# A change to a kernel

A Trainium2 kernel in raw Bass. Each change is traced through the code before it is run; then its result is given, and at the end why.

## The inputs

From the reference program:

~~~python
D_MODEL = 1024
BATCH = 1
SEQ = 1024
DEPTH = 1
GRID_W = 64
HEAD_DIM = 64
D_MIX = D_MODEL
A_HEADS = 8
A_KV_HEADS = 2
B_HEADS = 8
A_WIDTH = A_HEADS * HEAD_DIM
A_KV_WIDTH = A_KV_HEADS * HEAD_DIM
B_WIDTH = B_HEADS * HEAD_DIM
SPLITS = (A_WIDTH, A_KV_WIDTH, A_KV_WIDTH, A_WIDTH, B_WIDTH, B_WIDTH, B_WIDTH, B_WIDTH)
D_IN = sum(SPLITS)
Q_BLOCK = 128
AXIS_DIM = HEAD_DIM // 2
ROPE_PAIRS = AXIS_DIM // 2
ROPE_THETA = 10000.0
NA_KH = 8
NA_KW = 16
NA_COL_BLOCK = 16
NA_BAND = NA_COL_BLOCK + NA_KW
EPS = 1e-6
A_HEAD_DIM = 64
A_WIDTH_2 = A_HEADS * A_HEAD_DIM
DECAY_LORA = 64
ICLR_LORA = 64
DECAY_SCALE = 0.6065306597
GN_EPS = 64e-5
QK_NOPE_DIM = 64
QK_ROPE_DIM = 32
V_HEAD_DIM = 64
Q_LORA_RANK = 256
KV_LORA_RANK = 128
B_WIDTH_2 = B_HEADS * V_HEAD_DIM
NORM_EPS = 1e-6
N_BRANCHES = 2
SHIFT_COLS = 3 * A_WIDTH_2 + DECAY_LORA + ICLR_LORA
IN_COLS = SHIFT_COLS + A_WIDTH_2 + Q_LORA_RANK + KV_LORA_RANK + QK_ROPE_DIM + B_WIDTH_2 + N_BRANCHES * D_MODEL
def setup_inputs(seed=0):
    out = dict(first_inputs(seed))
    for name, value in second_inputs(seed + 1).items():
        if name != "x":
            out[name + "_2"] = value
    return out
def setup_inputs(seed=0):
    import zlib
    import numpy as np
    out = dict(_drawn_inputs(seed))
    spreads = {}
    factors = {'norm_gain': 8.0,
     'q_norm_a': 8.0,
     'k_norm_a': 8.0,
     'na_rpb': 8.0,
     'b_gate_2': 8.0,
     'k_k_2': 49.144,
     'gn_bias_2': 58.593,
     'g_q_2': 8.0,
     'g_kv_2': 7.947,
     'w0_2': 3.376,
     'w_decay_up_2': 6.012,
     'w_iclr_up_2': 2.888,
     'k_a_2': 8.0,
     'gn_gain_2': 8.0}
    for name, (base, spread) in spreads.items():
        noise = np.random.default_rng([zlib.crc32(name.encode()), seed]).standard_normal(out[name].shape)
        drawn = base * np.exp(spread * noise) if base else spread * noise
        out[name] = __import__('jax').numpy.asarray(drawn.astype(out[name].dtype))
    for name, factor in factors.items():
        out[name] = (out[name] * factor).astype(out[name].dtype)
    return out
~~~

## The kernel

This version passes the check below. Parts that the changes do not touch are left out, as marked.

~~~python
from contextlib import ExitStack
import numpy as np
import concourse.bass as bass
from concourse import mybir
F = mybir.dt.float32
R = mybir.dt.float32r
I32 = mybir.dt.int32
ALU = mybir.AluOpType
ACT = mybir.ActivationFunctionType
X = mybir.AxisListType.X
KB = 1024
T = 1024
D = 1024
NT = 8
NEG = -1.0e30
DECAY = 0.6065306597
C_ID, C_CAUS, C_BLK, C_BLKM, C_COL = 0, 128, 256, 384, 512
# ... lines 18 to 65 left out
    def __init__(self, sem, engine=None, step=1):
        self.sem, self.engine, self.step, self.n, self.at = sem, engine, step, 0, {}
    def up(self, key):
        self.n += self.step
        self.mark(key)
        if self.engine is not None:
            self.engine.last = (self.sem, self.n)
        return self.step
# ... lines 74 to 94 left out
        self.engine, self.seen = engine, {}
    def wait_ge(self, sem, value):
        if Event.tables_known and value and self.seen.get(id(sem), 0) < value:
            self.seen[id(sem)] = value
            self.engine.wait_ge(sem, value)
# ... lines 100 to 103 left out
def tile128(i):
    return slice(128 * i, 128 * i + 128)
def half512(half):
    return slice(512 * half, 512 * half + 512)
def build(nc, a, out):
    ctx = ExitStack()
    with ctx:
        EVENTS = []
        def event(name, engine=None, step=1):
# ... lines 113 to 118 left out
        def sb(shape, dt, offset):
            count[0] += 1
            return nc.alloc_sbuf_tensor_at(f"t{count[0]}", shape, dt, offset=BASE + offset)
        PE, ACTE, DVE, POOL = Engine(), Engine(), Engine(), Engine()
        EVERY = (PE, ACTE, DVE, POOL)
        ps_all = ctx.enter_context(nc.psum_tensor("ps", [128, 4096], F))
        banks = [ps_all[:, 512 * i:512 * (i + 1)] for i in range(8)]
        ALL = tuple(range(8))
        HIGH = tuple(range(6))
        where = {}
        def psum(key):
            return banks[where.get(key, 0)]
        RA, RW, RC, RS, W0 = 0, 64 * KB, 104 * KB, 108 * KB, 114 * KB
# ... lines 132 to 142 left out
        NMX = sb([128, 16], F, RS + 4096)
        RSM = sb([128, 16], F, RS + 4160)
        RIN = sb([128, 16], F, RS + 4224)
# ... lines 146 to 211 left out
        slots = [Slot(n) for n in range(2)]
        OB = sb([128, 8, 512], F, W0)
        CN = sb([128, 8, 416], F, W0 + 16 * KB)
        RT = sb([128, 2, 8, 2, 16], F, W0 + 29 * KB)
        CTH = sb([128, 3, T], R, W0 + 31 * KB)
        CTL = sb([128, 3, T], R, W0 + 43 * KB)
        VN = sb([128, 8, 512], F, W0 + 55 * KB)
# ... lines 219 to 224 stand in the diff
        KTM = sb([96, 8, T], F, RA + 32 * KB)
        YBH = sb([128, 4, T], R, W0 + 16 * KB)
        YBL = sb([128, 4, T], R, W0 + 32 * KB)
        ZT = sb([128, T], F, W0 + 48 * KB)
        YAH = sb([128, 4, T], R, W0 + 48 * KB)
        YAL = sb([128, 4, T], R, W0 + 64 * KB)
        GA = [sb([128, T], F, W0 + (80 + 4 * i) * KB) for i in range(2)]
# ... lines 232 to 237 left out
        def cst(col, n):
            return CST[:, col:col + n]
        ident = cst(C_ID, 128)
        def mask(col, n):
            return bc(cst(col, 64), 1, n)
# ... lines 243 to 277 left out
        UKV = len(wplan)
# ... lines 279 to 300 left out
        d_fg, d_rst, d_lw, d_cn, d_zt, d_gp = (landing(n) for n in ("fg", "rst", "lw", "cn", "zt", "gp"))
# ... lines 302 to 309 left out
        dense_mm, tile_tr, vec_tr, head_tr, score_mm, prob_tr, value_mm, out_mm = by(
            PE, "dense_mm", "tile_tr", "vec_tr", "head_tr", "score_mm", "prob_tr", "value_mm", "out_mm")
        prep_mm, turn_tr, gram_mm, inv_mm, plan_mm, chain_mm, norm_mm, lat_tr = by(
            PE, "prep_mm", "turn_tr", "gram_mm", "inv_mm", "plan_mm", "chain_mm", "norm_mm", "lat_tr")
        w_hi, square, tile_hi, qkv_out, rope_sq, gate_a, split_hi, head_q, prob, prob_hi, value_hi, value_t = by(
            ACTE, "w_hi", "square", "tile_hi", "qkv_out", "rope_sq", "gate_a", "split_hi", "head_q", "prob", "prob_hi", "value_hi", "value_t")
        qk_hi, v_out, g_out, g_silu, dense_out, prep_a, inv_a, plan_a, norm_a, lat_a, merge_a = by(
            ACTE, "qk_hi", "v_out", "g_out", "g_silu", "dense_out", "prep_a", "inv_a", "plan_a", "norm_a", "lat_a", "merge_a")
        w_lo_v, norm_v, tile_lo, rope_v, gain_v, split_lo, head_k, top, prob_lo, attn_v, pos_v, vec_v, value_lo = by(
            DVE, "w_lo_v", "norm_v", "tile_lo", "rope_v", "gain_v", "split_lo", "head_k", "top", "prob_lo", "attn_v", "pos_v", "vec_v", "value_lo")
        qk_lo, mixed_v, resid_v, prep_v, gram_v, inv_v, plan_v, chain_v, norm2_v, lat_v, merge_v = by(
# ... lines 321 to 324 left out
        class Weights:
# ... lines 326 to 328 left out
            def fetch_next(self):
                n = self.ready + (self.coming is not None)
                if n < len(wplan) and self.coming is None:
                    if self.fetch:
                        self.fetch(n)
                    self.coming = [n, 0]
            def split(self, rest):
                if self.coming is None:
                    return
                n, m = self.coming
                for p in range(m, wlast(n) + 1 if rest and not n else m + 1):
                    if self.part:
                        self.part(n, p)
                self.coming[1] = p + 1
                if p == wlast(n):
                    self.coming, self.ready = None, self.ready + 1
                elif rest:
                    self.split(True)
            def enter(self):
                self.b += 1
                if self.ready <= self.b:
                    self.fetch_next()
                    self.split(True)
                self.fetch_next()
                self.ticks = [0, 0]
            def tick(self, products):
                self.ticks[0] += products
                while self.coming is not None and self.coming[0] <= self.b + (2 if self.b == OUT1 + 1 else 1) and self.ticks[0] >= 20 + 9 * self.ticks[1]:
                    self.ticks[1] += 1
                    self.split(False)
                    if self.b in EARLY:
                        self.fetch_next()
            def leave(self, *others):
                for b in (*others, self.b):
                    if self.left:
                        self.left(b)
                if self.ready == self.b + 1:
                    self.split(True)
        HEADS = ((512, 2), (0, 4), (256, 4))
        A_ITEMS = [(kv, h, i) for kv in range(2) for i in range(NT) for h in range(4)]
# ... lines 369 to 374 stand in the diff
        class Pairs:
            def __init__(self, z0, items, tiles):
                self.z0, self.items, self.tiles = z0, items, [list(tiles(item)) for item in items]
            def __len__(self):
                return len(self.items)
            def halves(self, n):
                return range((len(self.tiles[n]) + 3) // 4)
            def place(self, n, half):
                at = self.tiles[n][0] - min(self.tiles[n - n % 2][0], self.tiles[n - n % 2 + 1][0])
                return at + 4 * half, at + min(4 * half + 4, len(self.tiles[n]))
            def products(self, p):
                a, b = self.tiles[2 * p], self.tiles[2 * p + 1]
# ... lines 387 to 391 left out
        PAIRS_A = Pairs(0, A_ITEMS, lambda item: range(8))
# ... lines 393 to 466 left out
        def pe_program(e, w):
            held = [[] for _ in range(8)]
            rot = [0]
            def bank_at(key, b, *emptied):
                for ev, k in held[b]:
                    w.wait_ge(*ev[k])
                held[b] = list(emptied)
                where[key] = b
                return banks[b]
            def bank(key, choice, *emptied):
                rot[0] += 1
                return bank_at(key, choice[rot[0] % len(choice)], *emptied)
# ... lines 479 to 487 left out
            def product(dst, lefts, rights, key, ready=None):
                n = len(lefts)
                for k in range(n):
                    (lh, ll), (rh, rl) = lefts[k], rights[k]
                    if ready:
                        ready(k)
                    e.matmul(dst, lh, rh, start=k == 0, stop=False)
                    e.matmul(dst, lh, rl, start=False, stop=False)
                    m = e.matmul(dst, ll, rh, start=False, stop=k == n - 1)
                m.then_inc(dense_mm.sem, dense_mm.up(key))
# ... lines 498 to 553 left out
            def paired(P, scores, values, pbuf, tbuf, otbuf, between=None):
                def turn(n):
# ... lines 556 to 562 left out
                def value(p):
                    z = P.z0 + 2 * p
                    ob = bank_at(("ot", z), 6, (value_t, z))
# ... lines 566 to 572 left out
                def outputs(p):
                    z = P.z0 + 2 * p
                    ob = bank_at(("o", z), 7, (attn_v, (z + 1, "out")))
# ... lines 576 to 593 left out
            def attention(z0, items, nk, scores, values, tbuf, between=None, outs=(6, 7)):
                n_items = len(items)
                def turn(n):
                    z = z0 + n
                    w.wait_ge(*prob[z])
                    pbuf, pt = tbuf
                    p = pbuf[z % len(pbuf)]
                    for half in range(2):
                        ks = range(4 * half, min(4 * half + 4, len(nk(items[n]))))
                        if not ks:
                            continue
                        ps = bank_at(("t", z, half), 4 + half, ((prob_lo, prob_hi)[half], (z, half)))
                        for k in ks:
                            wd = nk(items[n])[k]
                            m = e.transpose(ps[0:wd, tile128(k % 4)], p[:, 128 * k:128 * k + wd], ident)
                        m.then_inc(prob_tr.sem, prob_tr.up((z, half)))
                def value(n):
                    z = z0 + n
                    widths = nk(items[n])
                    ob = bank_at(("o", z), outs[z % 2], (attn_v, (z, "out")))
                    w.wait_ge(*prob_lo[z, 0])
                    if len(widths) > 4:
                        w.wait_ge(*prob_hi[z, 1])
                    pt = tbuf[1][z % len(tbuf[1])]
                    for k, wd in enumerate(widths):
                        m = e.matmul(ob[:, 0:64], pt[0:wd, tile128(k)], values(items[n], k)[0:wd], start=k == 0, stop=k == len(widths) - 1)
                    m.then_inc(value_mm.sem, value_mm.up(z))
                for n in range(n_items + 2):
                    if n < n_items:
                        z = z0 + n
                        for b in (2 * (z % 2), 2 * (z % 2) + 1):
                            bank_at(("s", z), b, *scores_read(z))
                        scores(items[n], ps_all[:, 1024 * (z % 2):1024 * (z % 2) + 1024], z)
                    if 1 <= n <= n_items:
                        turn(n - 1)
                    if n >= 2:
                        value(n - 2)
                    if between:
                        between(n)
# ... lines 633 to 665 left out
            for hh in range(2):
# ... lines 667 to 694 left out
                for inner in range(2):
                    def scores(item, ps, z):
                        _, h, i, inner = item
                        wd, k0, _ = window(i, inner)
                        for what in "qk":
                            w.wait_ge(*qk_hi[what, hh, 1, 1])
                            w.wait_ge(*qk_lo[what, hh, 1, 1])
                        pr, c = slice(64 * (h % 2), 64 * (h % 2) + 64), h // 2
                        for s in range(0, wd, 512):
                            ks = slice(k0 + s, k0 + s + min(512, wd - s))
                            o = ps[:, s:s + min(512, wd - s)]
                            e.matmul(o, QH[pr, c, tile128(i)], KH[pr, c, ks], start=True, stop=False)
                            e.matmul(o, QL[pr, c, tile128(i)], KH[pr, c, ks], start=False, stop=False)
                            m = e.matmul(o, QH[pr, c, tile128(i)], KL[pr, c, ks], start=False, stop=True)
                        m.then_inc(score_mm.sem, score_mm.up(z))
                    def values(item, k):
# ... lines 711 to 781 left out
            def unit(il, u):
# ... lines 783 to 826 left out
                def turn(name, src, *ready):
# ... lines 828 to 935 left out
                yb = bank_at((u, "yb"), 3 * n + 2, (chain_v, (u, "y")))
# ... lines 937 to 958 left out
                m = e.matmul(ps[:, 0:TU], cst(C_BLKM, 128), S.YT[:, :], start=True, stop=True)
# ... lines 960 to 976 left out
            for k in range(3):
                for g in range(2):
                    il.fill(1.3)
                    key = (k, g)
                    ps = bank(("ct", k, g), HIGH, (lat_a, ("ct", k, g)), (lat_v, ("ct", k, g)))
                    w.wait_ge(*lat_v["cn", 4 * g + 3])
                    for i in range(4):
                        m = e.transpose(ps[:, tile128(i)], CN[:, 4 * g + i, tile128(k)], ident)
                    m.then_inc(lat_tr.sem, lat_tr.up(("ct", k, g)))
            il.rest()
# ... lines 987 to 1002 stand in the diff
                for i in range(4):
                    m = e.transpose(ps[0:32, tile128(i)], CN[:, 4 * half + i, 384:416], ident)
                m.then_inc(lat_tr.sem, lat_tr.up(("kr", half)))
            def turn_queries(i):
                for g in range(2):
                    ps = bank(("qt", i, g), ALL, ((lat_v, lat_a)[g], ("qt", i, g)))
                    w.wait_ge(*lat_v["rot", i])
                    for h in range(4):
                        m = e.transpose(ps[0:96, tile128(h)], QN[i % 2][:, 96 * (4 * g + h):96 * (4 * g + h) + 96], ident)
                    m.then_inc(lat_tr.sem, lat_tr.up(("qt", i, g)))
            hi, lo = enter()
            for i in range(NT):
                for g in range(2):
                    ps = bank(("qn", i, g), ALL, (lat_a, ("qn", i, g)))
                    w.wait_ge(*lat_a["ct", 1, i // 4])
                    w.wait_ge(*lat_v["ct", 1, i // 4])
                    product(ps[:, 0:384], [(CTH[:, k, tile128(i)], CTL[:, k, tile128(i)]) for k in range(2)],
                            [(hi[:, k, 384 * g:384 * g + 384], lo[:, k, 384 * g:384 * g + 384]) for k in range(2)], ("qn", i, g))
# ... lines 1021 to 1030 stand in the diff
                w.wait_ge(*lat_a["km", 3, 1])
# ... lines 1032 to 1057 stand in the diff
                acts = ((YAH, YAL), (YBH, YBL))[br]
                for c in range(2):
                    for half in range(2):
                        key = ("mg", x, c, half)
                        ps = bank(key, ALL, (merge_v, (x, c, half, "gate")))
                        def ready(k):
                            if br:
                                w.wait_ge(*lat_a["yb", k, half])
                                w.wait_ge(*lat_p["yb", k, half])
# ... lines 1067 to 1072 left out
            for n in range(4):
                hi, lo = enter()
                for i in range(NT):
                    ps = bank(("wo", n, i), ALL, (merge_a, ("wo", n, i)))
# ... lines 1077 to 1081 left out
        def act_program(e, w):
            def part(b, p):
                o = slice(512 * p, min(512 * p + 512, wsize(b)))
                w.wait_ge(*d_w[b])
                if wbefore(b) is not None:
                    w.wait_ge(*dense_mm["block", wbefore(b)])
                if wslot(b) == 2:
                    for q in EVERY:
                        w.wait_ge(*q["attention b", 1])
                e.activation(WHI[wslot(b)][:, o], WST[:, o], ACT.Copy).then_inc(w_hi.sem, w_hi.up((b, p)))
            wt = Weights(part=part)
            def tile_part(phase, i, g):
                key = (phase, i, g)
                w.wait_ge(*tile_tr[key])
                e.activation(AH[:, 4 * g:4 * g + 4, tile128(i)], psum(key).rearrange("p (k c) -> p k c", c=128), ACT.Copy).then_inc(
# ... lines 1097 to 1168 left out
            def attention(z0, items, width, bufs, between=None):
                pbuf, tbuf = bufs
                n_items = len(items)
                biased = 64 <= z0 < 128
                for n in range(n_items + 2):
                    if n < n_items:
                        z, wd = z0 + n, width(items[n])
                        p = pbuf[z % len(pbuf)][:, 0:wd]
                        w.wait_ge(*top[z])
                        if n >= len(pbuf) and not biased:
                            w.wait_ge(*prob_tr[z - len(pbuf), (width(items[n - len(pbuf)]) - 1) // 512])
                        src = p if biased else ps_all[:, 1024 * (z % 2):1024 * (z % 2) + wd]
                        e.activation(p, src, ACT.Exp, bias=NMX[:, z % 16:z % 16 + 1], scale=1.0, accum_out=RSM[:, z % 16:z % 16 + 1]).then_inc(
                            prob.sem, prob.up(z))
                    if 1 <= n <= n_items and width(items[n - 1]) > 512:
                        z, wd = z0 + n - 1, width(items[n - 1])
                        w.wait_ge(*prob_tr[z, 1])
                        if n - 1 >= len(tbuf) and not biased:
                            w.wait_ge(*value_mm[z - len(tbuf)])
                        rows, cols = (64, 128) if wd == 576 else (128, wd - 512)
                        e.activation(tbuf[z % len(tbuf)][0:rows, 512:512 + cols], psum(("t", z, 1))[0:rows, 0:cols], ACT.Copy).then_inc(
                            prob_hi.sem, prob_hi.up((z, 1)))
                    if between:
                        between(n)
            def paired(P, pbuf, tbuf, otbuf, between=None):
                for n in range(-1, len(P) + 2):
# ... lines 1195 to 1203 left out
                    if n + 1 < len(P):
                        z, wd = P.z0 + n + 1, 128 * len(P.tiles[n + 1])
# ... lines 1206 to 1208 left out
                        e.activation(pbuf[z % 2][:, 0:wd], ps_all[:, 1024 * (z % 2):1024 * (z % 2) + wd], ACT.Exp, bias=NMX[:, z % 16:z % 16 + 1],
                                     scale=1.0, accum_out=RSM[:, z % 16:z % 16 + 1]).then_inc(prob.sem, prob.up(z))
# ... lines 1211 to 1317 left out
            def dense(il):
                for what, key, k in dense_walk(il, wt):
                    if what == "pause":
                        yield
                    elif what == "out":
# ... lines 1323 to 1328 left out
                        if key[0] == "c":
                            wd = (256, 160)[key[1]]
# ... lines 1331 to 1334 left out
            def unit(il, u):
# ... lines 1336 to 1369 left out
                def turn(name):
# ... lines 1371 to 1374 left out
                        e.activation(ZA_[:, MP:2 * MP, 0:64], pv[:, :, 64:128], ACT.Copy).then_inc(prep_a.sem, prep_a.up((u, "turn", "a")))
# ... lines 1376 to 1455 left out
            for t, dst in enumerate(TAB[1:3]):
                il.fill(3)
                w.wait_ge(*lat_v["angle", t])
                e.activation(dst[:, :, :], dst[:, :, :], ACT.Sin).then_inc(lat_a.sem, lat_a.up(("sin", t)))
            w.wait_ge(*d_cn["all"])
            for i in range(NT):
                il.fill(0.9)
                w.wait_ge(*ACTE.last)
                e.activation(JK3[:, :], CN[:, i, 0:256], ACT.Square, accum_out=STAT[:, 64 + 2 * i:65 + 2 * i]).then_inc(lat_a.sem, lat_a.up(("sq", i, 0)))
                w.wait_ge(*ACTE.last)
                e.activation(JK3[:, 0:128], CN[:, i, 256:384], ACT.Square, accum_out=STAT[:, 65 + 2 * i:66 + 2 * i]).then_inc(lat_a.sem, lat_a.up(("sq", i, 1)))
            for i in range(NT):
                il.fill(0.9)
            for k in range(3):
                for g in range(2):
                    il.fill(1.3)
                    w.wait_ge(*lat_tr["ct", k, g])
                    w.wait_ge(*vec_v["vec"])
                    e.activation(CTH[:, k, half512(g)], psum(("ct", k, g)), ACT.Identity, scale=vec("g_q", k) if k < 2 else vec("g_kv")).then_inc(
                        lat_a.sem, lat_a.up(("ct", k, g)))
            il.rest()
            ACTE.end("latent ready")
# ... lines 1478 to 1494 stand in the diff
                    lat_a.sem, lat_a.up(("qt", i, 1)))
# ... lines 1496 to 1502 stand in the diff
                    e.activation(QN[i % 2][:, 384 * g:384 * g + 384], psum(("qn", i, g))[:, 0:384], ACT.Copy, scale=96.0 ** -0.5).then_inc(
                        lat_a.sem, lat_a.up(("qn", i, g)))
# ... lines 1505 to 1529 stand in the diff
            w.wait_ge(*vec_v["vec"])
            for x, (br, n) in enumerate(MERGES):
                wt.enter()
                for c in range(2):
                    u = 2 * x + c
                    ct = 2 * n + c
                    w.wait_ge(*d_ga[u % 2][u])
                    e.activation(GA[u % 2][:, :], GA[u % 2][:, :], ACT.Sigmoid, bias=vec("b_gate", 8 * br + ct)).then_inc(merge_a.sem, merge_a.up(("gate", u)))
                    if x < 2:
                        j = 2 * x + c
                        w.wait_ge(*d_ya[j]["in"])
                        e.activation(YAH[:, j, :], YAL[:, j, :].bitcast(F), ACT.Copy).then_inc(merge_a.sem, merge_a.up(("ya", j)))
                    for half in range(2):
                        wt.tick(12)
                        if br == 0:
                            w.wait_ge(*merge_v[x, c, half, "sum"])
                            e.activation(AH[:, ct, half512(half)], M2[half][:, :], ACT.Copy).then_inc(merge_a.sem, merge_a.up(("m", ct, half)))
# ... lines 1547 to 1550 left out
            for n in range(4):
                wt.enter()
                for i in range(NT):
                    wt.tick(12)
                    w.wait_ge(*dense_mm["wo", n, i])
                    e.activation(OT[:, i, 256 * n:256 * n + 256], psum(("wo", n, i))[:, 0:256], ACT.Copy).then_inc(merge_a.sem, merge_a.up(("wo", n, i)))
# ... lines 1557 to 1560 left out
        def dve_program(e, w):
# ... lines 1562 to 1567 left out
            def mean_square(phase, i, c0):
                w.wait_ge(*square[phase, i])
                e.tensor_scalar(STAT[:, c0 + 8 + i:c0 + 9 + i], STAT[:, c0 + i:c0 + i + 1], 1.0 / D, 1e-6, ALU.mult, ALU.add).then_inc(
# ... lines 1571 to 1593 left out
                                X, ALU.add).then_inc(rope_v.sem, rope_v.up(("sum", (i, n))))
# ... lines 1595 to 1597 left out
            def rope(i, n):
                c0, heads = HEADS[n]
                wd, z = 64 * heads, i % 2
# ... lines 1601 to 1617 left out
            def rope_end(i, n):
                c0, heads = HEADS[n]
                wd, z = 64 * heads, i % 2
# ... lines 1621 to 1683 left out
            def attention(z0, items, width, bufs, stat, out_of, between=None):
                pbuf, tbuf = bufs
                n_items = len(items)
                biased = 64 <= z0 < 128
                for n in range(n_items + 2):
                    if n < n_items:
                        stat(items[n], z0 + n, n)
                    if 1 <= n <= n_items:
                        z, wd = z0 + n - 1, min(512, width(items[n - 1]))
                        w.wait_ge(*prob_tr[z, 0])
                        if n - 1 >= len(tbuf) and not biased:
                            w.wait_ge(*value_mm[z - len(tbuf)])
                        e.tensor_copy(tbuf[z % len(tbuf)][:, 0:wd], psum(("t", z, 0))[:, 0:wd]).then_inc(prob_lo.sem, prob_lo.up((z, 0)))
                    if n >= 2:
                        z = z0 + n - 2
                        c = slice(z % 16, z % 16 + 1)
                        w.wait_ge(*prob[z])
                        e.reciprocal(RIN[:, c], RSM[:, c]).then_inc(attn_v.sem, attn_v.up((z, "sum")))
                        w.wait_ge(*value_mm[z])
                        w.wait_ge(*attn_v[z, "sum"])
                        o, gate = out_of(items[n - 2])
                        if gate is None:
                            e.tensor_scalar(o, psum(("o", z))[:, 0:64], RIN[:, c], None, ALU.mult).then_inc(attn_v.sem, attn_v.up((z, "out")))
                        else:
                            w.wait_ge(*gate)
                            e.scalar_tensor_tensor(out=o, in0=psum(("o", z))[:, 0:64], scalar=RIN[:, c], in1=o, op0=ALU.mult, op1=ALU.mult).then_inc(
                                attn_v.sem, attn_v.up((z, "out")))
                    if between:
                        between(n)
            def maximum(src, z):
                e.tensor_reduce(NMX[:, z % 16:z % 16 + 1], src, X, ALU.max, negate=True).then_inc(top.sem, top.up(z))
# ... lines 1715 to 1730 left out
                        e.reciprocal(RIN[:, c:c + 2], RSM[:, c:c + 2]).then_inc(attn_v.sem, attn_v.up((z, "sum")))
# ... lines 1732 to 1786 left out
            for hh in range(2):
# ... lines 1788 to 1813 left out
                            mixed_v.sem, mixed_v.up(("gated", i)))
# ... lines 1815 to 1819 left out
                for inner in range(2):
                    z0 = FIRST_Z["b", hh, inner]
                    def biased_row(item, z, n):
                        _, h, i, inner = item
                        wd, _, j0 = window(i, inner)
# ... lines 1825 to 1970 left out
                e.tensor_tensor(BK[:, :, 0, :], ch3(TM[:, :]), ch3(E3[:, :]), ALU.mult).then_inc(*did("b0"))
# ... lines 1972 to 2065 left out
                e.tensor_tensor(YT[:, :], psum((u, "yb"))[:, 0:TU], S.YL[:, :, :].rearrange("p c t -> p (c t)"), ALU.add).then_inc(
                    chain_v.sem, chain_v.up((u, "y")))
# ... lines 2068 to 2086 left out
                e.tensor_tensor(YT[:, :], YT[:, :], ZAT[:, :], ALU.mult).then_inc(*normal("gated"))
# ... lines 2088 to 2105 left out
            def latent(key):
                return lat_v.sem, lat_v.up(key)
# ... lines 2108 to 2116 left out
            for t, (dst, turn_, add) in enumerate(((sinT, 0.0, 0.0), (cosT, 0.25, float(np.pi / 2)))):
# ... lines 2118 to 2129 left out
                e.scalar_tensor_tensor(out=f2(dst), in0=f2(yy), scalar=-c3, in1=f2(dst), op0=ALU.mult, op1=ALU.add).then_inc(*latent(("c3", t)))
                w.wait_ge(*lat_v["c3", t])
                e.tensor_scalar(dst, dst, add, None, ALU.add).then_inc(*latent(("added", t)))
                w.wait_ge(*lat_v["added", t])
# ... lines 2134 to 2136 left out
            w.wait_ge(*lat_a["sq", 7, 1])
            s_in = STAT[:, 64:80].rearrange("p (i s) -> p s i", s=2)
            s_ms = STAT[:, 80:96].rearrange("p (i s) -> p s i", s=2)
            for s, width in ((0, 256), (1, 128)):
                e.tensor_scalar(s_ms[:, s, :], s_in[:, s, :], 1.0 / width, 1e-6, ALU.mult, ALU.add).then_inc(*latent(("ms", s)))
# ... lines 2142 to 2147 left out
            def rotate(x4, cos, sin, key):
# ... lines 2149 to 2152 left out
                w.wait_ge(*lat_v[key, "sin1"])
                e.tensor_tensor(x4[:, :, 0, :], RA_[:, :, 0, :], RB_[:, :, 0, :], ALU.subtract).then_inc(*latent((key, "first")))
                e.tensor_tensor(x4[:, :, 1, :], RA_[:, :, 1, :], RB_[:, :, 1, :], ALU.add).then_inc(*latent(key))
            w.wait_ge(*lat_a["sin", 1])
            rotate(CN[:, :, 384:416].rearrange("p i (f c) -> p i f c", f=2), cosT, sinT, "kp")
            for k in range(3):
                for g in range(2):
                    il.fill(1.3)
                    w.wait_ge(*lat_a["ct", k, g])
                    e.scalar_tensor_tensor(out=CTL[:, k, half512(g)], in0=psum(("ct", k, g)), scalar=vec("g_q", k) if k < 2 else vec("g_kv"),
                                           in1=CTH[:, k, half512(g)].bitcast(F), op0=ALU.mult, op1=ALU.subtract).then_inc(*latent(("ct", k, g)))
            il.rest()
            DVE.end("latent ready")
            for q in EVERY:
                w.wait_ge(*q["latent ready"])
            wt.enter()
            for j in range(4):
# ... lines 2170 to 2176 stand in the diff
            def turn_queries(i):
                w.wait_ge(*lat_tr["qt", i, 0])
                e.tensor_copy(QTM[:, 0:4, tile128(i)], psum(("qt", i, 0))[0:96, :].rearrange("p (h c) -> p h c", c=128)).then_inc(*latent(("qt", i, 0)))
            wt.enter()
            for i in range(NT):
                pe4 = QN[i % 2][:, :].rearrange("p (h c) -> p h c", c=96)[:, :, 64:96].rearrange("p h (f c) -> p h f c", f=2)
                w.wait_ge(*lat_a["qn", i, 1])
                rotate(pe4, bc(cosT[:, i, :], 1, 8), bc(sinT[:, i, :], 1, 8), ("rot", i))
# ... lines 2185 to 2214 stand in the diff
            def merged(key):
                return merge_v.sem, merge_v.up(key)
            for x, (br, n) in enumerate(MERGES):
                wt.enter()
                for c in range(2):
                    u, ct, g = 2 * x + c, 2 * n + c, 2 * (n % 2) + c
                    z = u % 2
# ... lines 2222 to 2225 left out
                    for half in range(2):
                        hs = half512(half)
                        w.wait_ge(*dense_mm["mg", x, c, half])
# ... lines 2229 to 2233 left out
                        else:
                            if (n, c) != (0, 0):
                                w.wait_ge(*merge_a["m", ct - 1, half])
                                w.wait_ge(*merge_v["m", ct - 1, half])
                            e.tensor_tensor(M2[half][:, :], psum(("mg", x, c, half)), GA[z][:, hs], ALU.mult).then_inc(*merged((x, c, half, "gate")))
                            w.wait_ge(*merge_v[x, c, half, "gate"])
                            e.tensor_tensor(M2[half][:, :], M2[half][:, :], MG[:, g, hs], ALU.add).then_inc(*merged((x, c, half, "sum")))
                            w.wait_ge(*merge_a["m", ct, half])
                            e.tensor_tensor(AL[:, ct, hs], M2[half][:, :], AH[:, ct, hs].bitcast(F), ALU.subtract).then_inc(*merged(("m", ct, half)))
# ... lines 2243 to 2257 left out
        def pool_program(e, w):
# ... lines 2259 to 2475 left out
            w.wait_ge(*lat_v["ms", 1])
            power(STAT[:, 96:112], STAT[:, 80:96], 16, "latent")
            for i in range(NT):
                il.fill(0.9)
            for _ in range(6):
                il.fill(1.3)
            il.rest()
            POOL.end("latent ready")
# ... lines 2484 to 2504 stand in the diff
                for half in range(2):
                    w.wait_ge(*lat_a["yb", k, half])
                    e.tensor_tensor(YBL[:, k, half512(half)], ZT[:, half512(half)], YBH[:, k, half512(half)].bitcast(F), ALU.subtract).then_inc(
                        lat_p.sem, lat_p.up(("yb", k, half)))
            POOL.end("latent")
            for q in EVERY:
                w.wait_ge(*q["latent"])
            for x in range(len(MERGES)):
                wt.enter()
                for _ in range(4):
                    wt.tick(12)
                wt.leave()
            POOL.end("merged")
            for n in range(4):
                wt.enter()
                for i in range(NT):
                    wt.tick(12)
# ... lines 2522 to 2524 left out
        def sp_program(e, w):
# ... lines 2526 to 2618 left out
            def dense(il):
                for what, key, k in dense_walk(il, wt):
                    if what == "pause":
                        yield
                    elif what == "store":
                        st, ld = STG[stage_of(key)], d_stage[stage_of(key)]
                        if key[0] == "c":
                            _, x, g = key
                            wd = (256, 160)[x]
# ... lines 2628 to 2649 left out
            def unit(il, u):
# ... lines 2651 to 2677 left out
                w.wait_ge(*norm2_v[u, "gated"])
# ... lines 2679 to 2707 left out
                il.fill(0.9)
            for _ in range(6):
                il.fill(1.3)
            il.rest()
            for m in range(3):
                d_stage[m].mark("all")
# ... lines 2714 to 2728 stand in the diff
                w.wait_ge(*stored("b", k))
                if k:
                    w.wait_ge(*lat_a["yb", k - 1, 1])
                    w.wait_ge(*lat_p["yb", k - 1, 1])
                e.dma_start(ZT[:, :], zb_d[k]).then_inc(d_zt.sem, d_zt.up(k))
            for q in EVERY:
                w.wait_ge(*q["latent"])
# ... lines 2736 to 2746 left out
            for x in range(len(MERGES)):
                wt.enter()
                for c in range(2):
                    for _ in range(2):
                        wt.tick(12)
# ... lines 2752 to 2812 left out
~~~

## The check

Each version is built for the chip and then run in the instruction-level simulator with its race detector on. The run must end, and the outputs must be finite and agree with the reference within bounds. A version can fail by a data race, a semaphore race, a deadlock, NaN or inf, wrong values, a read of memory that it has not written, or a refusal by the build. The simulator fills memory that was never written with NaN and refuses most reads of bytes that still belong to an earlier tile.

## Change 1, to the kernel above

~~~diff
--- before.py
+++ after.py
@@ -219,6 +219,8 @@
         QN = [sb([128, 768], F, W0 + (71 + 3 * i) * KB) for i in range(2)]
         PM = [sb([128, T], F, W0 + (77 + 4 * i) * KB) for i in range(2)]
         PTM = [sb([128, T], F, W0 + (85 + 4 * i) * KB) for i in range(2)]
+        PMS = [sb([128, 512], F, W0 + (71 + 2 * i) * KB) for i in range(2)]
+        PTMS = [sb([128, 512], F, W0 + o * KB) for o in (75, 52)]
         TAB = [sb([128, 8, 16], F, W0 + 77 * KB + 512 * i) for i in range(5)]
         JK3 = sb([128, 256], F, W0 + 85 * KB)
         QTM = sb([96, 8, T], F, RA)
@@ -369,6 +371,11 @@
         B_ITEMS = {(hh, inner): [(hh, h, i, inner) for h in range(4) for i in ((2, 3, 4, 5) if inner else (0, 1, 6, 7))]
                    for hh in range(2) for inner in range(2)}
         M_ITEMS = [(h, i) for h in range(8) for i in (7, 0, 6, 1, 5, 2, 4, 3)]
+        M_Z = 128
+        def m_place(n):
+            turn, small = n // 2 % 2, n % 2
+            wd = 128 * (M_ITEMS[n][1] + 1)
+            return wd, (4 if small else 2 * turn), (PMS if small else PM)[turn][:, 0:wd], (PTMS if small else PTM)[turn]
         def window(i, inner):
             row0 = 2 * i - 4 if inner else (0 if i < 2 else 8)
             return 576 if inner else 512, 64 * row0, row0 - 2 * i + 6
@@ -987,16 +994,12 @@
             PE.end("latent ready")
             hi, lo = enter()
             kh, vh, kl, vl = hi[:, 0, 0:512], hi[:, 0, 512:1024], lo[:, 0, 0:512], lo[:, 0, 512:1024]
-            for i in range(NT):
-                ps = bank(("vn", i), ALL, (lat_a, ("vn", i)))
-                w.wait_ge(*lat_a["ct", 2, i // 4])
-                w.wait_ge(*lat_v["ct", 2, i // 4])
-                product(ps, [(CTH[:, 2, tile128(i)], CTL[:, 2, tile128(i)])], [(vh, vl)], ("vn", i))
             for j in range(4):
                 for half in range(2):
                     ps = bank(("km", j, half), ALL, (lat_v, ("km", j, half)), (lat_a, ("km", j, half)))
+                    w.wait_ge(*lat_a["ct", 2, half])
+                    w.wait_ge(*lat_v["ct", 2, half])
                     product(ps, [(kh[:, tile128(j)], kl[:, tile128(j)])], [(CTH[:, 2, half512(half)], CTL[:, 2, half512(half)])], ("km", j, half))
-            wt.leave()
             for half in range(2):
                 ps = bank(("kr", half), ALL, (lat_v, ("kr", half)))
                 w.wait_ge(*lat_v["kp"])
@@ -1021,10 +1024,12 @@
                 if i:
                     turn_queries(i - 1)
             turn_queries(NT - 1)
-            wt.leave()
             PE.end("latent queries")
-            def scores(item, ps, z):
-                h, i = item
+            def latent_scores(n):
+                h, i = M_ITEMS[n]
+                wd, b0, _, _ = m_place(n)
+                for b in range(b0, b0 + (wd + 511) // 512):
+                    bank_at(("s", M_Z + n), b, (prob, M_Z + n))
                 w.wait_ge(*lat_v["qt", i, 0])
                 w.wait_ge(*lat_a["qt", i, 1])
                 w.wait_ge(*lat_v["km", 3, 1])
@@ -1032,26 +1037,58 @@
                 w.wait_ge(*lat_v["kr", 1])
                 if h:
                     w.wait_ge(*lat_p["kr", h])
-                wd = 128 * (i + 1)
                 for s in range(0, wd, 512):
-                    ks = slice(s, s + min(512, wd - s))
-                    m = e.matmul(ps[:, ks], QTM[:, h, tile128(i)], KTM[:, h, ks], start=True, stop=True)
-                m.then_inc(score_mm.sem, score_mm.up(z))
-            def latent_values(item, k):
+                    ks = slice(s, min(s + 512, wd))
+                    m = e.matmul(ps_all[:, 512 * b0 + s:512 * b0 + ks.stop], QTM[:, h, tile128(i)], KTM[:, h, ks], start=True, stop=True)
+                m.then_inc(score_mm.sem, score_mm.up(M_Z + n))
+            def latent_turn(n):
+                z = M_Z + n
+                wd, _, p, _ = m_place(n)
+                w.wait_ge(*prob[z])
+                for half in range((wd + 511) // 512):
+                    ps = bank_at(("t", z, half), 5 + half, ((prob_lo, prob_hi)[half], (z, half)))
+                    for k in range(4 * half, min(4 * half + 4, wd // 128)):
+                        m = e.transpose(ps[:, tile128(k % 4)], p[:, tile128(k)], ident)
+                    m.then_inc(prob_tr.sem, prob_tr.up((z, half)))
+            def latent_value(n):
+                z = M_Z + n
+                wd, _, _, pt = m_place(n)
+                ob = bank_at(("o", z), 6 + n % 2, (attn_v, (z, "out")))
+                w.wait_ge(*prob_lo[z, 0])
+                if wd > 512:
+                    w.wait_ge(*prob_hi[z, 1])
                 w.wait_ge(*lat_a["vn", NT - 1])
-                return VN[:, k, 64 * item[0]:64 * item[0] + 64]
-            wt.fetch_next()
-            wt.split(True)
-            def during(n):
-                k = n // 16 - 1
-                if n % 16 == 1 and k >= 0:
-                    for half in range(2):
-                        ps = bank_at(("ob", k, half), 6 + half, (lat_v, ("gated", k, half)))
-                        w.wait_ge(*attn_v[128 + 16 * k + 15, "out"])
-                        for i in range(4):
-                            m = e.transpose(ps[:, tile128(i)], OB[:, 4 * half + i, tile128(k)], ident)
-                        m.then_inc(lat_tr.sem, lat_tr.up(("ob", k, half)))
-            attention(128, M_ITEMS, lambda item: [128] * (item[1] + 1), scores, latent_values, (PM, PTM), during)
+                h = M_ITEMS[n][0]
+                for k in range(wd // 128):
+                    m = e.matmul(ob[:, 0:64], pt[:, tile128(k)], VN[:, k, 64 * h:64 * h + 64], start=k == 0, stop=k == wd // 128 - 1)
+                m.then_inc(value_mm.sem, value_mm.up(z))
+            def turn_outputs(k, half, b):
+                ps = bank_at(("ob", k, half), b, (lat_v, ("gated", k, half)))
+                w.wait_ge(*attn_v[M_Z + 16 * k + 15, "out"])
+                for i in range(4):
+                    m = e.transpose(ps[:, tile128(i)], OB[:, 4 * half + i, tile128(k)], ident)
+                m.then_inc(lat_tr.sem, lat_tr.up(("ob", k, half)))
+            def latent_products(tiles):
+                for i in tiles:
+                    ps = bank_at(("vn", i), 5 + i % 3, (lat_a, ("vn", i)))
+                    product(ps, [(CTH[:, 2, tile128(i)], CTL[:, 2, tile128(i)])], [(vh, vl)], ("vn", i))
+            for n in range(64 + 3):
+                if n < 64:
+                    latent_scores(n)
+                if n < 2:
+                    latent_products(range(5) if n == 0 else range(5, NT))
+                    if n:
+                        wt.leave(UKV)
+                        wt.fetch_next()
+                        wt.split(True)
+                if 2 <= n < 66:
+                    latent_turn(n - 2)
+                if n >= 3:
+                    latent_value(n - 3)
+                if n > 16 and n % 16 in (3, 5):
+                    turn_outputs(n // 16 - 1, n % 16 // 4, 7)
+            for half in range(2):
+                turn_outputs(3, half, 5 + half)
             PE.end("latent")
             for x, (br, n) in enumerate(MERGES):
                 hi, lo = enter()
@@ -1478,17 +1515,11 @@
             for q in EVERY:
                 w.wait_ge(*q["latent ready"])
             wt.enter()
-            for i in range(NT):
-                wt.tick(3)
-                w.wait_ge(*dense_mm["vn", i])
-                e.activation(VN[:, i, :], psum(("vn", i)), ACT.Copy).then_inc(lat_a.sem, lat_a.up(("vn", i)))
             for j in range(4):
                 for half in range(2):
-                    wt.tick(3)
                     w.wait_ge(*dense_mm["km", j, half])
                     w.wait_ge(*lat_v["km", j, half])
                     e.activation(KTM[0:64, 2 * j + 1, half512(half)], psum(("km", j, half))[64:128, :], ACT.Copy).then_inc(lat_a.sem, lat_a.up(("km", j, half)))
-            wt.leave()
             def turn_queries(i):
                 w.wait_ge(*lat_tr["qt", i, 1])
                 e.activation(QTM[:, 4:8, tile128(i)], psum(("qt", i, 1))[0:96, :].rearrange("p (h c) -> p h c", c=128), ACT.Copy).then_inc(
@@ -1496,7 +1527,6 @@
             wt.enter()
             for i in range(NT):
                 for g in range(2):
-                    wt.tick(4.5)
                     w.wait_ge(*dense_mm["qn", i, g])
                     if i > 1:
                         w.wait_ge(*lat_tr["qt", i - 2, 1])
@@ -1505,25 +1535,48 @@
                 if i:
                     turn_queries(i - 1)
             turn_queries(NT - 1)
-            wt.leave()
             ACTE.end("latent queries")
             for m in range(3):
                 w.wait_ge(*d_stage[m]["all"])
             for q in EVERY:
                 w.wait_ge(*q["latent queries"])
-            wt.fetch_next()
-            def during(n):
-                k, m = n // 16, n % 16
-                if n == 10:
+            def latent_products(tiles):
+                for i in tiles:
+                    w.wait_ge(*dense_mm["vn", i])
+                    e.activation(VN[:, i, :], psum(("vn", i)), ACT.Copy).then_inc(lat_a.sem, lat_a.up(("vn", i)))
+            def split_outputs(k, half):
+                w.wait_ge(*lat_v["gated", k, half])
+                e.activation(YBH[:, k, half512(half)], ZT[:, half512(half)], ACT.Copy).then_inc(lat_a.sem, lat_a.up(("yb", k, half)))
+            for n in range(64 + 3):
+                if 2 <= n < 66 and m_place(n - 2)[0] > 512:
+                    z = M_Z + n - 2
+                    wd, _, _, pt = m_place(n - 2)
+                    w.wait_ge(*prob_tr[z, 1])
+                    if n - 2 >= 4:
+                        w.wait_ge(*value_mm[z - 4])
+                    e.activation(pt[:, 512:wd], psum(("t", z, 1))[:, 0:wd - 512], ACT.Copy).then_inc(prob_hi.sem, prob_hi.up((z, 1)))
+                if n < 64:
+                    z = M_Z + n
+                    wd, b0, p, _ = m_place(n)
+                    w.wait_ge(*top[z])
+                    if n >= 4:
+                        w.wait_ge(*prob_tr[z - 4, (m_place(n - 4)[0] - 1) // 512])
+                    e.activation(p, ps_all[:, 512 * b0:512 * b0 + wd], ACT.Exp, bias=NMX[:, z % 16:z % 16 + 1], scale=1.0,
+                                 accum_out=RSM[:, z % 16:z % 16 + 1]).then_inc(prob.sem, prob.up(z))
+                if n < 2:
+                    latent_products(range(5) if n == 0 else range(5, NT))
+                if n == 6:
+                    wt.leave(UKV)
+                elif n == 13:
+                    wt.fetch_next()
                     wt.split(True)
-                if m == 12 and k < 4:
-                    w.wait_ge(*d_zt[k])
-                    e.activation(ZT[:, :], ZT[:, :], ACT.Silu).then_inc(lat_a.sem, lat_a.up(("zt", k)))
-                elif m == 1 and k:
-                    for half in range(2):
-                        w.wait_ge(*lat_v["gated", k - 1, half])
-                        e.activation(YBH[:, k - 1, half512(half)], ZT[:, half512(half)], ACT.Copy).then_inc(lat_a.sem, lat_a.up(("yb", k - 1, half)))
-            attention(128, M_ITEMS, lambda item: 128 * (item[1] + 1), (PM, PTM), during)
+                if n < 64 and n % 16 == 12:
+                    w.wait_ge(*d_zt[n // 16])
+                    e.activation(ZT[:, :], ZT[:, :], ACT.Silu).then_inc(lat_a.sem, lat_a.up(("zt", n // 16)))
+                elif n > 16 and n % 16 in (4, 6):
+                    split_outputs(n // 16 - 1, n % 16 // 5)
+            for half in range(2):
+                split_outputs(3, half)
             ACTE.end("latent")
             for q in EVERY:
                 w.wait_ge(*q["latent"])
@@ -2170,7 +2223,6 @@
                 for half in range(2):
                     w.wait_ge(*dense_mm["km", j, half])
                     e.tensor_copy(KTM[0:64, 2 * j, half512(half)], psum(("km", j, half))[0:64, :]).then_inc(*latent(("km", j, half)))
-            wt.leave()
             for half in range(2):
                 w.wait_ge(*lat_tr["kr", half])
                 e.tensor_copy(KTM[64:96, 0, half512(half)], psum(("kr", half))[0:32, :]).then_inc(*latent(("kr", half)))
@@ -2185,30 +2237,49 @@
                 if i:
                     turn_queries(i - 1)
             turn_queries(NT - 1)
-            wt.leave()
             DVE.end("latent queries")
             for m in range(3):
                 w.wait_ge(*d_stage[m]["all"])
             for q in EVERY:
                 w.wait_ge(*q["latent queries"])
-            def causal_row(item, z, n):
-                wd = 128 * (item[1] + 1)
-                ps = ps_all[:, 1024 * (z % 2):1024 * (z % 2) + wd]
-                w.wait_ge(*score_mm[z])
-                e.tensor_tensor(ps[:, wd - 128:wd], ps[:, wd - 128:wd], cst(C_CAUS, 128), ALU.add).then_inc(attn_v.sem, attn_v.up((z, "masked")))
-                w.wait_ge(*attn_v[z, "masked"])
-                maximum(ps, z)
+            wt.leave(UKV)
             wt.fetch_next()
             wt.split(True)
-            def during(n):
-                k = n // 16 - 1
-                if n % 16 == 1 and k >= 0:
-                    for half in range(2):
-                        w.wait_ge(*lat_tr["ob", k, half])
-                        w.wait_ge(*lat_a["zt", k])
-                        e.tensor_tensor(ZT[:, half512(half)], ZT[:, half512(half)], psum(("ob", k, half)), ALU.mult).then_inc(*latent(("gated", k, half)))
-            attention(128, M_ITEMS, lambda item: 128 * (item[1] + 1), (PM, PTM), causal_row,
-                      lambda item: (OB[:, item[1], 64 * item[0]:64 * item[0] + 64], None), during)
+            def gate_outputs(k, half):
+                w.wait_ge(*lat_tr["ob", k, half])
+                w.wait_ge(*lat_a["zt", k])
+                e.tensor_tensor(ZT[:, half512(half)], ZT[:, half512(half)], psum(("ob", k, half)), ALU.mult).then_inc(*latent(("gated", k, half)))
+            for n in range(64 + 3):
+                if 2 <= n < 66:
+                    z = M_Z + n - 2
+                    wd, _, _, pt = m_place(n - 2)
+                    wd = min(wd, 512)
+                    w.wait_ge(*prob_tr[z, 0])
+                    if n - 2 >= 4:
+                        w.wait_ge(*value_mm[z - 4])
+                    e.tensor_copy(pt[:, 0:wd], psum(("t", z, 0))[:, 0:wd]).then_inc(prob_lo.sem, prob_lo.up((z, 0)))
+                if n < 64:
+                    z = M_Z + n
+                    wd, b0, _, _ = m_place(n)
+                    ps = ps_all[:, 512 * b0:512 * b0 + wd]
+                    w.wait_ge(*score_mm[z])
+                    e.tensor_tensor(ps[:, wd - 128:wd], ps[:, wd - 128:wd], cst(C_CAUS, 128), ALU.add).then_inc(attn_v.sem, attn_v.up((z, "masked")))
+                    w.wait_ge(*attn_v[z, "masked"])
+                    maximum(ps, z)
+                if n >= 3:
+                    z = M_Z + n - 3
+                    h, i = M_ITEMS[n - 3]
+                    c = slice(z % 16, z % 16 + 1)
+                    w.wait_ge(*prob[z])
+                    e.reciprocal(RIN[:, c], RSM[:, c]).then_inc(attn_v.sem, attn_v.up((z, "sum")))
+                    w.wait_ge(*value_mm[z])
+                    w.wait_ge(*attn_v[z, "sum"])
+                    e.tensor_scalar(OB[:, i, 64 * h:64 * h + 64], psum(("o", z))[:, 0:64], RIN[:, c], None, ALU.mult).then_inc(
+                        attn_v.sem, attn_v.up((z, "out")))
+                if n > 16 and n % 16 in (3, 5):
+                    gate_outputs(n // 16 - 1, n % 16 // 4)
+            for half in range(2):
+                gate_outputs(3, half)
             DVE.end("latent")
             for q in EVERY:
                 w.wait_ge(*q["latent"])
@@ -2484,21 +2555,16 @@
             for q in EVERY:
                 w.wait_ge(*q["latent ready"])
             wt.enter()
-            for _ in range(16):
-                wt.tick(3)
-            wt.leave()
             w.wait_ge(*lat_v["kr", 1])
             w.wait_ge(*POOL.last)
             for h in range(1, 8):
                 e.tensor_copy(KTM[64:96, h, :], KTM[64:96, 0, :]).then_inc(lat_p.sem, lat_p.up(("kr", h)))
             w.wait_ge(*lat_p["kr", 7])
             wt.enter()
-            for _ in range(16):
-                wt.tick(4.5)
-            wt.leave()
             POOL.end("latent queries")
             for q in EVERY:
                 w.wait_ge(*q["latent queries"])
+            wt.leave(UKV)
             wt.fetch_next()
             wt.split(True)
             for k in range(4):
@@ -2714,15 +2780,10 @@
             for q in EVERY:
                 w.wait_ge(*q["latent ready"])
             wt.enter()
-            for _ in range(16):
-                wt.tick(3)
-            wt.leave()
             wt.enter()
-            for _ in range(16):
-                wt.tick(4.5)
-            wt.leave()
             for q in EVERY:
                 w.wait_ge(*q["latent queries"])
+            wt.leave(UKV)
             wt.fetch_next()
             wt.split(True)
             for k in range(4):
~~~

### Trace

1. Hunks in order.
   - Buffers: `PMS` at W0+71K and W0+73K, `PTMS` at W0+75K and W0+52K, 2 KiB each.
   - `m_place`: width, score bank, P and P^T buffer per item.
   - PE: vn products leave the UKV block, km gains ct waits, leaves move, and scores/turn/value/outputs run over banks 0-7.
   - ACT: vn copies, exp, high P^T copy; `leave(UKV)` at n == 6, next split at n == 13.
   - DVE: leave before the loop; low P^T copy, mask, maximum, output, gating.
   - POOL and SP: ticks removed, `leave(UKV)` after the "latent queries" waits.

2. Overlaps, offsets from W0.
   - QN is 71-74 and 74-77. `PMS` takes 71-75 and `PTMS[0]` takes 75-77, all over QN. QN's last readers are the PE transposes of `turn_queries(NT - 1)`, issued before `PE.end("latent queries")`. ACT waits on that end before its first exp, and DVE before its first copy.
   - PM 77-85 and PTM 85-93 are unchanged.
   - VN is 55-71, clear of the new buffers.
   - CTH is 31-43 and CTL 43-55, with CTL plane 2 at 51-55. `PTMS[1]` at 52-54 therefore covers CTL[:, 2] tiles 2..5, and ZT at 48-52 covers tiles 0 and 1. The vn products now read plane 2 after the barrier, so both overlaps need an order.

3. Can DVE write `PTMS[1]` before the vn products finish? Its first user is n = 3 (turn 1, small). DVE copies it at trip 5 after `w.wait_ge(*prob_tr[z, 0])`. PE issues that transpose at trip 5, after all vn matmuls of trips 0 and 1. The Trainium skill's TensorE page says matmuls start and complete in program order, and a transpose is a matmul, so the count proves those reads done. The overlap is ordered.

4. Can SP's first ZT DMA land over CTL tiles 0 and 1 too early? For k = 0 the printed waits are "latent queries" and `stored("b", 0)`; neither covers vn. Between them stand `leave(UKV)`, `fetch_next`, `split(True)`.
   - Weights count: at UKV's enter, UQ is coming. At UQ's enter, `split(True)` makes ready UQ+1, and `fetch_next` starts UKV+2. `leave` sees ready == b + 1 and advances. The next `fetch_next` fetches UKV+3.
   - ACT splits every block from the one `WST[:, o]`, so a fetch of UKV+3 must follow the split of UKV+2. SP's fetch body is left out, but the passing code needs that wait for its own staging buffer.
   - ACT makes that w_hi at trip 6, after `w.wait_ge(*dense_mm["vn", i])` for all eight tiles in trips 0 and 1.
   - SP's queue then issues ZT after the fetch's wait. The order holds on this inference.

5. YBH 16-32 and YBL 32-48 also cover CTH/CTL. The first write is `split_outputs(0, 0)` at ACT trip 20, and POOL follows `lat_a["yb", ...]`; both come long after vn.

6. PSUM banks. Big items (even n) take banks 0,1 or 2,3; small items take bank 4. `bank_at` waits for the previous holder's `prob`: n-4 for big, n-2 for small.
   - Turn halves use 5 and 6; outputs use 6 (even) and 7 (odd).
   - Trip 0: scores 0, then vn tiles in 5,6,7,5,6. Tile 3 waits vn 0, which ACT copies after exp 0; exp 0 needs only DVE's maximum 0.
   - Trip 1: tiles 5,6,7 in 7,5,6.
   - Trip 2: turn(0) in 5 and 6 waits vn 6 and vn 7.
   - Trip 4: turn(2) half 1 in bank 6 waits attn out 0, made in DVE trip 3 after value(0) of PE trip 3.
   - Trip 5: value(2) in bank 6 waits `prob_hi` of 2, ACT trip 4. No cycle appears and each bank has one open user.

7. Output banks. PE trip 19 does value(16) in 6, then turn_outputs(0, 0) in 7, after out 15 (DVE trip 18). Value(17) at trip 20 waits gated(0, 0), DVE trip 19. Trip 21 does half 1, and value(19) at trip 22 waits DVE trip 21. ACT splits at 20 and 22. Trips 35, 37, 51, 53 give k = 1, 2. The last pair, k = 3, goes to banks 5 and 6, held by prob_lo of 63 and out of 62, and waits for out 63 = item 16*3+15.

8. Reuse of P and P^T. Four buffers rotate by n mod 4. ACT waits `prob_tr[z - 4, ...]` of the last half before rewriting P. DVE and ACT wait `value_mm[z - 4]` before rewriting P^T. Small widths are at most 512, which fits 2 KiB; every big item is 640 to 1024 wide, so `prob_hi` exists. NMX/RSM turn over every 16 items, and DVE at trip n has already read the sums of n-4.

9. First reads. KTM: PE waits km 3,1 from both engines, kr 1 and, for h > 0, lat_p kr. QTM: it waits both qt halves of tile i. VN: it waits `lat_a["vn", NT - 1]`. km now runs first and has its own `ct` waits for plane 2.

10. UKV's weights stay live past UQ's enter. ACT waits `dense_mm["block", wbefore(b)]` before overwriting a slot. PE marks UKV at trip 1 after the last vn product, assuming the usual `left` body. Entering UQ before leaving UKV blocks only if both share a slot, which two adjacent live blocks cannot.

11. Is there a deadlock over the splits? POOL's `leave(UKV)` waits for ACT's trip 6. SP's fetch of UKV+3 waits for the UKV+2 split, after ACT trip 6; ACT trip 12 needs `d_zt[0]`, issued after that fetch; trip 13 needs d_w of UKV+3. This is consistent.
    DVE now leaves, and so splits UKV+2, before its trip 0, while ACT makes that w_hi at trip 6 and needs DVE's `top` from trip 0. If DVE made a w_lo part of UKV+2, that would be a cycle. DVE's part body is left out. In the earlier code DVE called `split(True)` for UKV+3 before the attention while ACT split it at trip 10, and that passed, so DVE does not wait on ACT for that merge block. UKV+2 is the neighbouring merge block, and DVE has no ticks in this phase or in the printed merge lines, while POOL had them in both. DVE most likely makes no w_lo here; this is not proved by a printed line.

12. Operand legality. Gating has one PSUM input, and the mask add has one PSUM input plus CST. Transposes in a bank do not accumulate, and the value group opens with `start=k == 0` in a bank already released.

13. Weighing. The riskiest new access is ZT's DMA over CTL plane 2, ordered through the WST reuse and ACT's vn waits before trip 6. The second is DVE's early leave, covered only by analogy with UKV+3. No printed line shows a fault, so the forecast is a pass, with a deadlock as the leading residual risk.

Verdict before the run: it passes the check (chance of passing: 79 in 100).

### Result

The version passed the check. It also gave the right result on a Trainium2 chip.

## Why change 1 passed

A near version failed with a data race:

~~~text
PsumBankConflict: PSUM bank conflict (core 0): PE WRITE(ps) and the earlier DVE READ(ps) both use PSUM bank 7, partitions 0-31, and nothing orders them: the earlier instruction is DVE instruction #2038 and engine PE is only synchronized with DVE instructions through #2034.
[cut]
~~~

From that version to this one:

~~~diff
--- before.py
+++ after.py
@@ -1054,6 +1054,5 @@
                 z = M_Z + n
                 wd, _, _, pt = m_place(n)
-                if n > 1:
-                    w.wait_ge(*attn_v[z - 2, "out"])
+                ob = bank_at(("o", z), 6 + n % 2, (attn_v, (z, "out")))
                 w.wait_ge(*prob_lo[z, 0])
                 if wd > 512:
@@ -1062,6 +1061,5 @@
                 h = M_ITEMS[n][0]
                 for k in range(wd // 128):
-                    m = e.matmul(banks[7][:, 64 * (n % 2):64 * (n % 2) + 64], pt[:, tile128(k)], VN[:, k, 64 * h:64 * h + 64],
-                                 start=k == 0, stop=k == wd // 128 - 1)
+                    m = e.matmul(ob[:, 0:64], pt[:, tile128(k)], VN[:, k, 64 * h:64 * h + 64], start=k == 0, stop=k == wd // 128 - 1)
                 m.then_inc(value_mm.sem, value_mm.up(z))
             def turn_outputs(k, half, b):
@@ -1086,10 +1084,8 @@
                 if 2 <= n < 66:
                     latent_turn(n - 2)
-                if n == 3:
-                    bank_at("values", 7)
                 if n >= 3:
                     latent_value(n - 3)
                 if n > 16 and n % 16 in (3, 5):
-                    turn_outputs(n // 16 - 1, n % 16 // 4, 6)
+                    turn_outputs(n // 16 - 1, n % 16 // 4, 7)
             for half in range(2):
                 turn_outputs(3, half, 5 + half)
@@ -2279,5 +2275,5 @@
                     w.wait_ge(*value_mm[z])
                     w.wait_ge(*attn_v[z, "sum"])
-                    e.tensor_scalar(OB[:, i, 64 * h:64 * h + 64], banks[7][:, 64 * (z % 2):64 * (z % 2) + 64], RIN[:, c], None, ALU.mult).then_inc(
+                    e.tensor_scalar(OB[:, i, 64 * h:64 * h + 64], psum(("o", z))[:, 0:64], RIN[:, c], None, ALU.mult).then_inc(
                         attn_v.sem, attn_v.up((z, "out")))
                 if n > 16 and n % 16 in (3, 5):
~~~

The weakest place is the value product of the latent loop. `ob = bank_at(("o", z), 6 + n % 2, (attn_v, (z, "out")))` keeps it right: consecutive items use different banks, and before a product the `held` waits of that bank run, so value(n) follows the DVE read of item n-2 or, where something else used the bank since, the read of that: in bank 6 ACT's `prob_hi` copy, in bank 7 the gating.

The near version put every product in bank 7, in alternating 64-column halves, and of the output reads waited only for `attn_v[z - 2, "out"]`. The output read of item z-1 was not awaited. The message reports a PE write and an earlier DVE read in bank 7, unordered, DVE #2038 against #2034. The pair is not named; likely #2038 is the `tensor_scalar` of z-1 and #2034 the `tensor_copy` behind `prob_lo[z, 0]`. In one DVE trip that copy, the mask add, the maximum, the reciprocal and the output follow each other, so the output is four instructions later.

The deciding rule is on the Trainium skill's PSUM page: two engines collide on a bank and quadrant even at disjoint columns. The message agrees, since it names only the bank and the partitions. In the passing version `turn_outputs` also moves to bank 7, where `bank_at` waits for the previous output, and the next odd value product waits for `gated`.

The trace in hindsight. Steps 6 and 7 decided it: they give outputs banks 6 and 7 and follow the holders' waits, trip by trip. Step 13 ranks the ZT load as riskiest; the near failure was in the value bank, which steps 6 and 7 had closed. 

Step 4 rests on the left-out fetch body, step 10 on the left-out `left` body and slot map, and step 11 on DVE's left-out `Weights` line. The pass settles the deadlock doubt of step 11 and, for the simulator's race check, the order of ZT against CTL in step 4; the chip run gave the right result, without showing that order by itself.

To carry over. When a change packs successive accumulator outputs into one PSUM bank at different columns, check that each TensorE write waits for the last read of that whole bank by another engine, not only of its own columns.
